# A change to a kernel

A Trainium2 kernel in Tile. Each change is traced through the code before it is run; then its result is given, and at the end why.

## The inputs

From the reference program:

~~~python
D_MODEL = 1024
BATCH = 1
SEQ = 2048
DEPTH = 1
MIX_WIDTH = D_MODEL
ATTN_WIDTH = MIX_WIDTH // 2
SGU_WIDTH = MIX_WIDTH - ATTN_WIDTH
HEAD_DIM = 64
N_Q_HEADS = ATTN_WIDTH // HEAD_DIM
N_KV_HEADS = 2
Q_PER_KV = N_Q_HEADS // N_KV_HEADS
KV_WIDTH = N_KV_HEADS * HEAD_DIM
WINDOW = 128
BLOCK = 128
ROPE_THETA = 500000.0
ROT_DIM = HEAD_DIM // 4
SGU_CHUNK = 128
N_SGU_GROUPS = 4
SGU_GROUP_DIM = SGU_WIDTH // N_SGU_GROUPS
D_FF = -(-8 * D_MODEL // (3 * 256)) * 256
IN_WIDTH = ATTN_WIDTH + 2 * KV_WIDTH + 2 * SGU_WIDTH
LN_EPS = 1e-5
ALPHA = (2.0 * DEPTH) ** 0.25
BETA = (8.0 * DEPTH) ** -0.25
kernel_name = "hybrid_swa_sink_gmlp_deepnorm_block"
_drawn_inputs = setup_inputs
def setup_inputs(seed: int = 0) -> dict:
    key = jax.random.key(seed)
    ks = jax.random.split(key, 24)
    f32 = jnp.float32
    L = DEPTH
    def nrm(k, shape, scale):
        return jax.random.normal(k, shape, f32) * scale
    x = jax.random.normal(ks[0], (BATCH, SEQ, D_MODEL), f32)
    positions = jnp.broadcast_to(jnp.arange(SEQ, dtype=jnp.int32)[None, :], (BATCH, SEQ))
    col_scale = jnp.concatenate([
        jnp.ones((ATTN_WIDTH + KV_WIDTH,), f32),
        jnp.full((KV_WIDTH,), BETA, f32),
        jnp.full((2 * SGU_WIDTH,), BETA, f32)])
    w_in = nrm(ks[1], (L, D_MODEL, IN_WIDTH), D_MODEL ** -0.5) * col_scale
    return {
        "x": x,
        "positions": positions,
        "ln_in_g": 1.0 + nrm(ks[2], (D_MODEL,), 0.02),
        "ln_in_b": nrm(ks[3], (D_MODEL,), 0.02),
        "w_in": w_in,
        "b_in": nrm(ks[4], (L, IN_WIDTH), 0.02),
        "attn_sinks": nrm(ks[5], (L, N_Q_HEADS), 0.5),
        "sgu_ln_g": 1.0 + nrm(ks[6], (L, SGU_WIDTH), 0.02),
        "sgu_ln_b": nrm(ks[7], (L, SGU_WIDTH), 0.02),
        "sgu_w": nrm(ks[8], (L, N_SGU_GROUPS, SGU_CHUNK, SGU_CHUNK), 0.5 * SGU_CHUNK ** -0.5),
        "sgu_b": 1.0 + nrm(ks[9], (L, N_SGU_GROUPS, SGU_CHUNK), 0.1),
        "w_out": nrm(ks[10], (L, MIX_WIDTH, D_MODEL), BETA * MIX_WIDTH ** -0.5),
        "b_out": nrm(ks[11], (L, D_MODEL), 0.02),
        "ln_mix_g": 1.0 + nrm(ks[12], (L, D_MODEL), 0.02),
        "ln_mix_b": nrm(ks[13], (L, D_MODEL), 0.02),
        "w_gate": nrm(ks[14], (L, D_MODEL, D_FF), BETA * D_MODEL ** -0.5),
        "w_up": nrm(ks[15], (L, D_MODEL, D_FF), BETA * D_MODEL ** -0.5),
        "w_down": nrm(ks[16], (L, D_FF, D_MODEL), BETA * D_FF ** -0.5),
        "ln_ffn_g": 1.0 + nrm(ks[17], (L, D_MODEL), 0.02),
        "ln_ffn_b": nrm(ks[18], (L, D_MODEL), 0.02),
    }
def setup_inputs(seed=0):
    import zlib
    import numpy as np
    out = dict(_drawn_inputs(seed))
    spreads = {}
    factors = {'ln_in_g': 2.76,
     'ln_in_b': 2.896,
     'b_in': 6.45,
     'attn_sinks': 64.0,
     'sgu_ln_g': 64.0,
     'sgu_ln_b': 64.0,
     'sgu_b': 4.612,
     'b_out': 11.341,
     'ln_mix_g': 7.935,
     'ln_mix_b': 7.599,
     'ln_ffn_g': 8.228,
     'ln_ffn_b': 8.338}
    for name, (base, spread) in spreads.items():
        noise = np.random.default_rng([zlib.crc32(name.encode()), seed]).standard_normal(out[name].shape)
        drawn = base * np.exp(spread * noise) if base else spread * noise
        out[name] = __import__('jax').numpy.asarray(drawn.astype(out[name].dtype))
    for name, factor in factors.items():
        out[name] = (out[name] * factor).astype(out[name].dtype)
    return out
~~~

## The kernel

This version passes the check below. Parts that the changes do not touch are left out, as marked.

~~~python
from contextlib import ExitStack
import concourse.bass as bass
import concourse.tile as tile
from concourse import mybir
from concourse.masks import make_identity
from concourse._compat import with_exitstack
F32 = mybir.dt.float32
F32R = mybir.dt.float32r
I32 = mybir.dt.int32
U32 = mybir.dt.uint32
AF = mybir.ActivationFunctionType
ALU = mybir.AluOpType
PSUM = bass.MemoryType.PSUM
MAN = {mybir.EngineType.Pool}
DRAM = bass.MemoryType.DRAM
P = 128
S = 2048
D = 1024
NT = S // P
KT = D // P
NQ = 8
NKV = 2
G = NQ // NKV
HD = 64
ROT = 16
HALF = ROT // 2
ATTN = 512
QKV = 768
SGW = 512
NH = SGW // P
DFF = 2816
NF = DFF // P
ALPHA = 2.0 ** 0.25
EPS = 1e-5
NEG = -1e30
SCALE = HD ** -0.5
HTOK = S // 2
HTT = HTOK // P
THETA = 500000.0
GROUPS = ((0, 6), (6, 8), (14, 8))
PI_SAFE = 3.1415925
HALF_PI = 1.5707963267948966
INV_2PI = 0.15915494309189535
MAGIC = 12582912.0
def f32b(ap):
    return ap.bitcast(F32)
def two_pi_parts():
    import math
    from fractions import Fraction
    rest = Fraction("6.283185307179586476925286766559005768394")
    parts = []
    for _ in range(3):
        m, e = math.frexp(float(rest))
        q = Fraction(math.floor(m * 2 ** 11)) * Fraction(2) ** (e - 11)
        parts.append(float(q))
        rest -= q
    return parts + [float(rest)]
@with_exitstack
def hybrid_block(ctx, tc, x, pos, ln_col, ln_in_g, ln_in_b, wqkv, wsu, wsv, b_qkv, b_su, b_sv, sinks,
# ... lines 60 to 62 left out
    V, A, PL, PE, SP = nc.vector, nc.scalar, nc.gpsimd, nc.tensor, nc.sync
    def pool(stack, name, bufs, **kw):
        return stack.enter_context(tc.tile_pool(name=name, bufs=bufs, reuse_waits="tile", **kw))
    dram = pool(ctx, "dram", 1, space=DRAM)
    mixd = [[dram.tile([P, NH, P], F32, name=f"mix_{i}_{j}") for j in range(2)] for i in range(NT)]
    hTd = [dram.tile([P, 2, KT, 2, P], F32, name=f"hTd_{i}") for i in range(NT // 2)]
    t2d = dram.tile([P, 4, 512], F32, name="t2d")
    hd = [dram.tile([P, D], F32, name=f"hd_{i}") for i in range(NT)]
    vd_ = [dram.tile([P, SGW], F32, name=f"vd_{i}") for i in range(NT)]
    zd = [dram.tile([P, D], F32, name=f"zd_{i}") for i in range(NT)]
    h2d = [dram.tile([P, D], F32, name=f"h2d_{i}") for i in range(NT)]
    h2T = [dram.tile([P, KT, 512], F32, name=f"h2T_{i}") for i in range(NT // 4)]
    aD = [[dram.tile([P, n, HTOK], F32, name=f"aD_{f}_{h}") for h in range(2)] for f, n in GROUPS]
    tD = {nm: dram.tile([P, 4, n, 512], F32, name=f"tD_{nm}")
          for nm, n in [("h0", 4)] + [(f"d{g}", GROUPS[g][1] // 2) for g in range(len(GROUPS))]}
    accd = [[dram.tile([P, D], F32, name=f"accd_{g}_{i}") for i in range(NT)]
            for g in range(len(GROUPS) - 1)]
    fpos = {f0 + e: (g, e) for g, (f0, n) in enumerate(GROUPS) for e in range(n)}
    base = pool(ctx, "base", 1)
    small = pool(ctx, "small", 3)
    front = ExitStack()
    pst = ExitStack()
    bc = {q: pool(ctx, "bc_" + q, 1, side="right") for q in ("b22", "t3")}
    rawp = pool(front, "rawp", 4, side="right")
    bsvp = pool(front, "bsvp", 1, side="right")
    bsv = bsvp.tile([P, SGW], F32, name="bsv")
    wsp = bsvp.tile([P, NH, 2, P], F32R, name="wsp")
    ident = base.tile([P, P], F32, name="ident")
    make_identity(nc, ident)
    nhalf = base.tile([P, 1], F32, name="nhalf")
    V.memset(nhalf, -0.5)
    gcol = base.tile([P, NH], F32, name="gcol")
    bcol = base.tile([P, NH], F32, name="bcol")
    sucol = base.tile([P, NH], F32, name="sucol")
    mcol = base.tile([P, 2, KT], F32, name="mcol")
    lncol = base.tile([P, 2, KT], F32, name="lncol")
    xrs = base.tile([P, NT], F32, name="xrs")
    xnm = base.tile([P, NT], F32, name="xnm")
    def raw(name):
        return rawp.tile([P, D], F32, tag="raw", name=name)
    def bcast(row_ap, name, p=None, tag="cst"):
        t = (p or cst).tile([P, D], F32, tag=tag, name=name, **({"bufs": 1} if tag == "rq" else {}))
        SP.dma_start(t, row_ap.partition_broadcast(P))
        return t
    def moments(src, n=D, rs=None):
        c = n // 512
        st = small.tile([P, 2, 6], F32, tag="st", name="st")
        mv = small.tile([P, 2], F32, tag="mv", name="mv")
        ve = small.tile([P, 1], F32, tag="ve", name="ve")
        if rs is None:
            rs = small.tile([P, 1], F32, tag="rs", name="rs")
        for j in range(c):
            V.bn_stats(st[:, j, :], src[:, j * 512:(j + 1) * 512])
        V.bn_aggr(mv, st[:, :c, :])
        V.tensor_scalar(ve, mv[:, 1:2], EPS, None, ALU.add)
        PL.tensor_tensor(rs, ve, nhalf, ALU.pow)
        return mv[:, 0:1], rs
    def normalize(dst, src, n=D):
        mu, rs = moments(src, n)
        V.tensor_scalar(dst, src, mu, rs, ALU.subtract, ALU.mult)
    def x_stats(src, i):
        return moments(src, rs=xrs[:, i:i + 1])[0]
    def x_moments(src, i, mu=None):
        if mu is None:
            mu = x_stats(src, i)
        V.tensor_scalar(xnm[:, i:i + 1], mu, xrs[:, i:i + 1], -1.0, ALU.mult, ALU.mult)
    def x_normalize(t, i, eng=None):
        if eng is A:
            A.activation(t, t, AF.Identity, bias=xnm[:, i:i + 1], scale=xrs[:, i:i + 1])
        else:
            (eng or PL).tensor_scalar(t, t, xrs[:, i:i + 1], xnm[:, i:i + 1], ALU.mult, ALU.add)
    def affine(dst, z, g, b, eng=None):
        (eng or PL).tensor_tensor(dst, z, g, ALU.mult)
        (eng or PL).tensor_tensor(dst, dst, b, ALU.add)
    def ln_fused(dst, src, g, b, parts, store):
        mu, rs = moments(src)
        w = D // parts
        for j in range(parts):
            cs = slice(j * w, (j + 1) * w)
            V.scalar_tensor_tensor(dst[:, cs], src[:, cs], mu, g[:, cs], ALU.subtract, ALU.mult)
            V.scalar_tensor_tensor(dst[:, cs], dst[:, cs], rs, b[:, cs], ALU.mult, ALU.add)
            store(cs)
    def split_w(dst_hi, dst_lo, src, hi_eng, lo_eng):
        if hi_eng is A:
            A.activation(dst_hi, src, AF.Copy)
        else:
            hi_eng.tensor_copy(dst_hi, src)
        lo_eng.tensor_tensor(dst_lo, src, f32b(dst_hi), ALU.subtract)
    ps2 = pool(pst, "ps2", 2, space=PSUM)
    ps1 = pool(pst, "ps1", 4, space=PSUM)
    a1 = ExitStack()
    a1w = ExitStack()
    wqp = pool(a1w, "wqp", 1, side="right")
    cst = pool(a1w, "cst", 2, side="right")
    c1 = pool(a1, "c1", 1)
    wk = pool(a1, "wk", 2)
    xt = {}
    def load_x(i):
        t = raw(f"x{i}")
        SP.dma_start(t, x[i * P:(i + 1) * P, :])
        xt[i] = t
    posi = c1.tile([P, NT], I32, name="posi")
    load_x(0)
    load_x(1)
    SP.dma_start(lncol, ln_col)
    SP.dma_start(posi, pos)
    hT = {}
    def x_pair(m, between=None):
        for e in range(2):
            hT[2 * m + e] = wk.tile([P, 2, KT, P], F32R, tag="hT", bufs=3, name=f"hT{2 * m + e}")
        for c in range(2):
            if between and c:
                between()
            ps = ps2.tile([P, 2, 4, P], F32, tag="two", name=f"pst{m}_{c}")
            ks = slice(4 * c, 4 * c + 4)
            for k in range(4):
                for e in range(2):
                    PE.transpose(ps[:, e, k], xt[2 * m + e][:, (4 * c + k) * P:(4 * c + k + 1) * P],
                                 ident)
            for k in range(4):
                kk = 4 * c + k
                A.activation(ps[:, :, k], ps[:, :, k], AF.Identity, bias=lncol[:, 1, kk:kk + 1],
                             scale=lncol[:, 0, kk:kk + 1])
            for e in range(2):
                t = hT[2 * m + e]
                A.activation(t[:, 0, ks], ps[:, e], AF.Copy)
                V.tensor_tensor(t[:, 1, ks], ps[:, e], f32b(t[:, 0, ks]), ALU.subtract)
        for e in range(2):
            SP.dma_start(hTd[m][:, :, :, e, :], f32b(hT[2 * m + e]))
    def x_gain(i):
        t = xt.pop(i)
        PL.tensor_tensor(t, t, g_in, ALU.mult)
        PL.tensor_tensor(t, t, bo, ALU.add)
        SP.dma_start(hd[i], t)
    wq = [wqp.tile([P, 2, QKV], F32R, name=f"wq{k}") for k in range(KT)]
    rwq = {}
    def load_wq(k):
        tag, bufs = (("pT", 2), ("pT", 2), ("hl", 2), ("hl", 2), ("qs", 2), ("qs", 2),
                     ("qT", 1), ("hT", 3))[k]
        rwq[k] = wk.tile([P, QKV], F32, tag=tag, bufs=bufs, name=f"rq{k}")
        SP.dma_start(rwq[k], wqkv[:, k, :])
    def split_wq(k, eng=None):
        split_w(wq[k][:, 0, :], wq[k][:, 1, :], rwq[k], eng or A, V)
    for k in range(KT):
        load_wq(k)
    load_x(2)
    load_x(3)
    bqkv = c1.tile([P, QKV], F32, name="bqkv")
    SP.dma_start(bqkv, b_qkv.partition_broadcast(P))
    sink = c1.tile([P, NQ], F32, name="sink")
    SP.dma_start(sink, sinks.partition_broadcast(P))
    nsink = c1.tile([P, NQ], F32, name="nsink")
    g_in = bcast(ln_in_g, "g_in")
    bo = bcast(ln_in_b, "bo")
    bot = bcast(b_out, "bot", wk, "rq")
    SP.dma_start(bsv, b_sv.partition_broadcast(P))
    SP.dma_start(sucol, b_su)
    SP.dma_start(gcol, sgu_g)
    SP.dma_start(bcol, sgu_b)
    SP.dma_start(mcol, mix_col)
    cos2 = c1.tile([P, NT, 2, HALF], F32, name="cos2")
    sin2 = c1.tile([P, NT, 2, HALF], F32, name="sin2")
    def rotary():
        inv = c1.tile([P, HALF], F32, name="inv")
        for j in range(HALF):
            PL.memset(inv[:, j:j + 1], THETA ** (-2.0 * j / ROT))
        posf = c1.tile([P, NT], F32, name="posf")
        V.tensor_copy(posf, posi)
        ang = c1.tile([P, NT, HALF], F32, name="ang")
        V.tensor_tensor(ang, posf.unsqueeze(2).broadcast_to([P, NT, HALF]),
                        inv.unsqueeze(1).broadcast_to([P, NT, HALF]), ALU.mult)
        kk = c1.tile([P, NT, HALF], F32, name="kk")
        kh = c1.tile([P, NT, HALF], F32R, name="kh")
        kl = c1.tile([P, NT, HALF], F32, name="kl")
        parts = two_pi_parts()
        for r in range(2):
            if r:
                yield
            V.tensor_scalar(kk, ang, INV_2PI, MAGIC, ALU.mult, ALU.add)
            V.tensor_scalar(kk, kk, -MAGIC, None, ALU.add)
            if r == 0:
                V.tensor_copy(kh, kk)
                V.tensor_tensor(kl, kk, f32b(kh), ALU.subtract)
            for j, c in enumerate(parts):
                if r == 0 and j < 3:
                    V.scalar_tensor_tensor(ang, f32b(kh), -c, ang, ALU.mult, ALU.add)
                    V.scalar_tensor_tensor(ang, kl, -c, ang, ALU.mult, ALU.add)
                else:
                    V.scalar_tensor_tensor(ang, kk, -c, ang, ALU.mult, ALU.add)
        V.tensor_scalar(ang, ang, PI_SAFE, -PI_SAFE, ALU.min, ALU.max)
        yield
        A.activation(sin2[:, :, 1, :], ang, AF.Sin)
        A.activation(kk, ang, AF.Abs)
        V.tensor_scalar(kk, kk, -1.0, HALF_PI, ALU.mult, ALU.add)
        A.activation(cos2[:, :, 0, :], kk, AF.Sin)
        V.tensor_copy(cos2[:, :, 1, :], cos2[:, :, 0, :])
        V.tensor_scalar(sin2[:, :, 0, :], sin2[:, :, 1, :], -1.0, None, ALU.mult)
    def res_bias():
        V.scalar_tensor_tensor(bo, bot, 1.0 / ALPHA, bo, ALU.mult, ALU.add)
    def qbias():
        V.tensor_scalar(nsink, sink, -1.0, None, ALU.mult)
    curm = c1.tile([P, P], F32, name="curm")
    PL.memset(curm, 1.0)
    PL.affine_select(curm, curm, pattern=[[-1, P]], compare_op=ALU.is_ge, fill=0.0,
                     base=0, channel_multiplier=1)
    curb = curm.bitcast(U32).unsqueeze(1).broadcast_to([P, G, P])
    kT = c1.tile([P, NKV, 2, 3, P], F32R, name="kT")
    vd, vf = {}, {}
    qTt = {}
    pproj = {}
    def inproj(i, c0, c1_, nm):
        ps = ps1.tile([P, 512], F32, tag="one", name=f"p{nm}{i}")
        t = hT[i]
        for k in range(KT):
            for n, (a, b) in enumerate(((0, 0), (0, 1), (1, 0))):
                PE.matmul(ps[:, :c1_ - c0], t[:, a, k, :], wq[k][:, b, c0:c1_],
                          start=(k == 0 and n == 0), stop=(k == KT - 1 and n == 2))
        pproj[i, nm] = ps
    qks = {}
    NR = NQ + 2 * NKV
    def kv_post(i):
        ps = pproj.pop((i, "kv"))
        t = wk.tile([P, NR * HD + P], F32, tag="qs", name=f"qkv{i}")
        kk = [v_.rearrange("p (g d) -> p g d", g=NKV).unsqueeze(2).broadcast_to([P, NKV, 2, HD])
              for v_ in (ps[:, :P], bqkv[:, ATTN:ATTN + P])]
        V.tensor_tensor(t[:, ATTN:NR * HD].rearrange("p (g e d) -> p g e d", g=NKV, e=2), *kk,
                        ALU.add)
        V.tensor_tensor(t[:, NR * HD:], ps[:, P:2 * P], bqkv[:, ATTN + P:], ALU.add)
        qks[i] = t
    def v_post(i):
        v = qks[i][:, NR * HD:]
        t = wk.tile([P, 2, NKV, 2, HD], F32R, tag="vd", bufs=3, name=f"vd{i}")
        src = [v]
        if i:
            dv = wk.tile([P, P], F32, tag="dv", bufs=1, name=f"dv{i}")
            V.tensor_tensor(dv, v, vf.pop(i - 1), ALU.subtract)
            src.append(dv)
        vf[i] = v
        for c, v_ in enumerate(src):
            v_ = v_.rearrange("p (g d) -> p g d", g=NKV)
            A.activation(t[:, c, :, 0], v_, AF.Copy)
            V.tensor_tensor(t[:, c, :, 1], v_, f32b(t[:, c, :, 0]), ALU.subtract)
        vd[i] = t
    def q_post(i):
        ps = pproj.pop((i, "q"))
        t = qks[i]
        V.tensor_tensor(t[:, :ATTN], ps, bqkv[:, :ATTN], ALU.add)
        rot = t[:, :NR * HD].rearrange("p (h d) -> p h d", d=HD)[:, :, :ROT]
        rot = rot.rearrange("p h (a b) -> p h a b", a=2)
        t1 = wk.tile([P, NR, 2, HALF], F32, tag="rt1q", bufs=1, name=f"rt1_{i}")
        t2 = wk.tile([P, NR, 2, HALF], F32, tag="rt2q", bufs=1, name=f"rt2_{i}")
        cb = cos2[:, i].unsqueeze(1).broadcast_to([P, NR, 2, HALF])
        sb = sin2[:, i].unsqueeze(1).broadcast_to([P, NR, 2, HALF])
        V.tensor_tensor(t1, rot, cb, ALU.mult)
        V.tensor_tensor(t2, rot[:, :, ::-1, :], sb, ALU.mult)
        V.tensor_tensor(rot, t1, t2, ALU.add)
    def k_transpose(i):
        pk = ps1.tile([P, 512], F32, tag="one", name=f"pk{i}")[:, :NKV * P]
        for g in range(NKV):
            c = (NQ + 2 * g) * HD
            PE.transpose(pk[:, g * P:(g + 1) * P], qks[i][:, c:c + P], ident)
        pk = pk.rearrange("p (g t) -> p g t", g=NKV)
        r = i % 3
        A.activation(kT[:, :, 0, r, :], pk, AF.Copy)
        V.tensor_tensor(kT[:, :, 1, r, :], pk, f32b(kT[:, :, 0, r, :]), ALU.subtract)
    def q_transpose(i):
        pq = ps1.tile([P, 512], F32, tag="one", name=f"pq{i}")
        for j in range(NQ // 2):
            PE.transpose(pq[:, j * P:(j + 1) * P], qks[i][:, j * P:(j + 1) * P], ident)
        qks.pop(i)
        qT = wk.tile([P, 2, NQ // 2, P], F32R, tag="qT", bufs=1, name=f"qT{i}")
        own = [slice(e * HD, (e + 1) * HD) for e in range(2)]
        his = [qT[own[e], e].rearrange("p h t -> p (h t)") for e in range(2)]
        for e in range(2):
            A.activation(his[e], pq[own[e]], AF.Copy)
        for e in range(2):
            V.tensor_tensor(qT[own[1 - e], e].rearrange("p h t -> p (h t)"), pq[own[e]],
                            f32b(his[e]), ALU.subtract)
        qTt[i] = qT
    pr = {}
    def scores(i):
        qT = qTt.pop(i)
        r = i % 3
        blocks = slice(r, r + 1) if i == 0 else (slice(0, 3, 2) if r == 0 else slice(r - 1, r + 1))
        cur = 1 if r or i == 0 else 0
        mx = wk.tile([P, NQ], F32, tag="mx", name=f"mx{i}")
        nm = wk.tile([P, NQ], F32, tag="nm", name=f"nm{i}")
        sm = wk.tile([P, NQ], F32, tag="sm", name=f"sm{i}")
        es = wk.tile([P, NQ], F32, tag="es", name=f"es{i}")
        pbs = []
        for g in range(NKV):
            ps = ps2.tile([P, G, 2, P], F32, tag="two", name=f"ps{i}_{g}")
            pb = wk.tile([P, G, P], F32, tag="pb", bufs=3, name=f"pb{i}_{g}")
            for j in range(G):
                for a in range(2):
                    PE.matmul(ps[:, j, 1:] if i == 0 else ps[:, j], qT[:, j % 2, (g * G + j) // 2, :],
                              kT[:, g, a, blocks], start=(a == 0), stop=(a == 1))
            if i == 0:
                PL.memset(pb, NEG)
            else:
                A.activation(pb, ps[:, :, 1 - cur], AF.Copy)
            V.copy_predicated(pb, curb, ps[:, :, cur])
            gs = slice(g * G, (g + 1) * G)
            V.tensor_reduce(mx[:, gs], pb, op=ALU.max, axis=mybir.AxisListType.X)
            pbs.append(pb)
        V.scalar_tensor_tensor(nm, mx, -SCALE, nsink, ALU.mult, ALU.min)
        V.tensor_tensor(es, sink, nm, ALU.add)
        for h in range(NQ):
            pb = pbs[h // G][:, h % G, :]
            A.activation(pb, pb, AF.Exp, bias=nm[:, h:h + 1], scale=SCALE,
                         accum_out=sm[:, h:h + 1])
        A.activation(es, es, AF.Exp)
        pr[i] = (pbs, sm, es)
    def softmax(i):
        pbs, sm, es = pr[i]
        V.tensor_tensor(sm, sm, es, ALU.add)
        V.reciprocal(sm, sm)
        for g, pb in enumerate(pbs):
            gs = slice(g * G, (g + 1) * G)
            PL.tensor_tensor(pb, pb, sm[:, gs].unsqueeze(2).broadcast_to([P, G, P]), ALU.mult)
    pT = {}
    def p_transpose(i):
        for g, pb in enumerate(pr.pop(i)[0]):
            ps = ps1.tile([P, G * P], F32, tag="one", name=f"pt{i}_{g}")
            for j in range(G):
                PE.transpose(ps[:, j * P:(j + 1) * P], pb[:, j, :], ident)
            hl = wk.tile([P, 2, G * P], F32R, tag="hl", name=f"hl{i}_{g}")
            A.activation(hl[:, 0], ps, AF.Copy)
            V.tensor_tensor(hl[:, 1], ps, f32b(hl[:, 0]), ALU.subtract)
            t = wk.tile([P, 2, G * P], F32R, tag="pT", name=f"pT{i}_{g}")
            PL.affine_select(t.rearrange("p a (j t) -> p (a j) t", j=G),
                             f32b(hl).rearrange("p a (j t) -> p (a j) t", j=G),
                             pattern=[[0, 2 * G], [1, P]], compare_op=ALU.is_ge, fill=0.0,
                             base=0, channel_multiplier=-1)
            pT[i, g] = (hl, t)
    ats = {}
    def pv(i, g):
        if g == 0:
            ats[i] = wk.tile([P, NH, P], F32, tag="at", name=f"at{i}")
        at = ats[i]
        t = pT.pop((i, g))
        po = ps1.tile([P, G * P], F32, tag="one", name=f"po{i}_{g}")
# ... lines 405 to 411 left out
        lo = wk.tile([HD, G * P], F32, tag="plo", name=f"plo{i}_{g}")
        A.activation(lo, po[HD:P, :], AF.Copy)
        V.tensor_tensor(at[g * HD:(g + 1) * HD].rearrange("p k t -> p (k t)"), po[0:HD, :], lo,
                        ALU.add)
        if g == NKV - 1:
            SP.dma_start(mixd[i][0], ats.pop(i))
    wsvt = [bc[q].tile([P, 2, 4, SGW], F32R, tag="b", name=f"wsv_{q}") for q in ("b22", "t3")]
    wsv_t = [wsvt[k // 4][:, :, k % 4, :] for k in range(KT)]
    rsv = {}
    def load_wsv(j):
        rsv[j] = wk.tile([P, 2, SGW], F32, tag="pT" if j < 2 else "hl", name=f"rsv{j}")
        SP.dma_start(rsv[j], wsv[:, 2 * j:2 * j + 2, :])
    def split_wsv(j):
        t = wsvt[j // 2][:, :, 2 * (j % 2):2 * (j % 2) + 2]
        split_w(t[:, 0], t[:, 1], rsv.pop(j), A, V)
    GT = 2
    NG = NT // GT
    hTg = {}
    sgp = []
    def load_hT(gi):
        t = sgp[gi > 0 and gi % 2 == 0].tile([P, 2, KT, GT * P], F32R, name=f"hTg{gi}", tag="hTg")
        PL.dma_start(t, hTd[gi].rearrange("p a k e t -> p a k (e t)"))
        for i in range(gi * GT, (gi + 1) * GT):
            if i > 3:
                zf[i] = sgp[1].tile([P, SGW], F32, tag="zf", bufs=4, name=f"zf{i}")
                SP.dma_start(zf[i], vd_[i])
        hTg[gi] = t
    def load_h0(e):
        hT[NT + e] = wk.tile([P, 2, KT, P], F32R, tag="hT", bufs=3, name=f"h0_{e}")
        PL.dma_start(hT[NT + e], hTd[e // 2][:, :, :, e % 2, :])
    zf = {}
    rsu = []
    def load_rsu():
        for j in range(4):
            t = (sgp[0].tile([P, 2, SGW], F32, tag="rsu", name=f"rsu{j}") if j % 2 else
                 wk.tile([P, 2, SGW], F32, tag="rq", bufs=1, name=f"rsu{j}"))
            rsu.append(t)
            SP.dma_start(t, wsu[:, 2 * j:2 * j + 2, :])
    rwst = []
    def load_ws():
        rws = raw("rws").rearrange("p (a h t) -> p a h t", a=2, h=NH)
        SP.dma_start(rws[:, 0], wsT)
        SP.dma_start(rws[:, 1], bs.partition_broadcast(P))
        PL.affine_select(rws[:, 0], rws[:, 0], pattern=[[0, NH], [1, P]], compare_op=ALU.is_ge,
                         fill=0.0, base=0, channel_multiplier=-1)
        split_w(wsp[:, :, 0], wsp[:, :, 1], rws[:, 0], V, V)
        rwst.append(rws)
    wsu_t = []
    def load_wsu():
        for k in range(KT):
            t = sgp[0].tile([P, 2, SGW], F32R, tag=f"wsu{k}", name=f"wsu{k}")
            split_w(t[:, 0, :], t[:, 1, :], rsu[k // 2][:, k % 2, :], A, V)
            wsu_t.append(t)
    zz = {}
    pvs = {}
    def sgu_v_mm(i):
        t = hT.pop(NT + i if i < 4 else i)
        pv_ = ps1.tile([P, SGW], F32, tag="one", name=f"psv{i}")
        for k in range(KT):
            for n, (a, b) in enumerate(((0, 0), (0, 1), (1, 0))):
                PE.matmul(pv_, t[:, a, k, :], wsv_t[k][:, b, :],
                          start=(k == 0 and n == 0), stop=(k == KT - 1 and n == 2))
        pvs[i] = pv_
    def sgu_v_post(i):
        gv = (sgp[1].tile([P, SGW], F32, tag="zf", bufs=4, name=f"gv{i}") if 1 < i < 4 else
              wk.tile([P, SGW], F32, tag="gv", name=f"gv{i}"))
        V.tensor_tensor(gv, pvs.pop(i), bsv, ALU.add)
        A.activation(gv, gv, AF.Gelu)
        normalize(gv, gv, SGW)
        if i < 4:
            z_split(i, gv)
        else:
            SP.dma_start(vd_[i], gv)
    def z_split(i, src):
        if i < 2:
            z = rawp.tile([P, 2, SGW], F32R, tag="raw", name=f"z{i}")
        else:
            z = sgp[1].tile([P, 2, SGW], F32R, tag="z", bufs=2, name=f"z{i}")
        split_w(z[:, 0, :], z[:, 1, :], src, A, V)
        zz[i] = z
    uu = {}
    def sgu_u(gi, hh):
        t = hTg[gi] if hh == 0 else hTg.pop(gi)
        if gi == 0 and hh == 0:
            uu[gi] = raw("u0").rearrange("p (h t) -> p h t", h=NH)
        elif hh == 0:
            uu[gi] = up.tile([P, NH, GT * P], F32, tag="u", name=f"u{gi}")
        u = uu[gi]
        pu = ps1.tile([P, 2, GT * P], F32, tag="one", name=f"pu{gi}_{hh}")
        for j in range(2):
            h = 2 * hh + j
            hs = slice(h * P, (h + 1) * P)
            for k in range(KT):
                for n, (a, b) in enumerate(((0, 0), (1, 0), (0, 1))):
                    PE.matmul(pu[:, j, :], wsu_t[k][:, a, hs], t[:, b, k, :],
                              start=(k == 0 and n == 0), stop=(k == KT - 1 and n == 2))
        for j in range(2):
            h = 2 * hh + j
            A.activation(u[:, h, :], pu[:, j, :], AF.Gelu, bias=sucol[:, h:h + 1])
    def sgu_mix(gi):
        sg = up.tile([P, NH, GT, P], F32, tag="sg", name=f"sg{gi}")
        zs_ = [zz.pop(gi * GT + e) for e in range(GT)]
        for hh in range(NH // 2):
            pm = ps2.tile([P, 2, GT, 2, P], F32, tag="two", name=f"pm{gi}_{hh}")
            for j in range(2):
                h = 2 * hh + j
                hs = slice(h * P, (h + 1) * P)
                for e in range(GT):
                    for a in range(2):
                        PE.matmul(pm[:, j, e].rearrange("p b t -> p (b t)"), zs_[e][:, a, hs],
                                  wsp[:, h].rearrange("p b t -> p (b t)"),
                                  start=(a == 0), stop=(a == 1))
            for b in range(2):
                for j in range(2):
                    h = 2 * hh + j
                    o = sg[:, h] if b else cc[:, h, :].unsqueeze(1).broadcast_to([P, GT, P])
                    V.scalar_tensor_tensor(sg[:, h], pm[:, j, :, b, :], gcol[:, h:h + 1], o,
                                           ALU.mult, ALU.add)
        return sg
    def sgu_gate(gi, sg):
        s2 = sg.rearrange("p h e t -> p h (e t)")
        V.tensor_tensor(s2, s2, uu[gi], ALU.mult)
        for e in range(GT):
            PL.dma_start(mixd[gi * GT + e][1], sg[:, :, e, :])
    REST = (4, 6, 8, 10)
    KVC = (ATTN, QKV, "kv")
    QC = (0, ATTN, "q")
    a1m = ExitStack()
    a1m.enter_context(tc.manual_schedule(engines=MAN))
    a1s = ExitStack()
    a1s.enter_context(tc.manual_schedule(engines={mybir.EngineType.Activation,
                                                  mybir.EngineType.DVE}))
    mu0 = x_stats(xt[0], 0)
    mu1 = x_stats(xt[1], 1)
    x_moments(None, 0, mu0)
    x_normalize(xt[0], 0, A)
    x_moments(None, 1, mu1)
    x_normalize(xt[1], 1, V)
    split_wq(0)
    split_wq(1)
    split_wq(2, PL)
    split_wq(3, PL)
    def more_wq():
        split_wq(4, PL)
        split_wq(5, PL)
    x_pair(0, more_wq)
    split_wq(6)
    split_wq(7)
    for j in range(4):
        load_wsv(j)
    load_x(4)
    load_x(5)
    inproj(0, *KVC)
    inproj(0, *QC)
    mu2 = x_stats(xt[2], 2)
    mu3 = x_stats(xt[3], 3)
    x_moments(None, 2, mu2)
    x_normalize(xt[2], 2, A)
    x_moments(None, 3, mu3)
    x_normalize(xt[3], 3, V)
    inproj(1, *KVC)
    inproj(1, *QC)
    rt_ = rotary()
    next(rt_)
    x_pair(1, lambda: next(rt_))
    for _ in rt_:
        pass
    qbias()
    kv_post(0)
    v_post(0)
    q_post(0)
    k_transpose(0)
    q_transpose(0)
    kv_post(1)
    v_post(1)
    q_post(1)
    x_moments(xt[4], 4)
    x_moments(xt[5], 5)
    res_bias()
    for j in range(4):
        split_wsv(j)
    a1s.close()
    for i in range(4):
        xt.pop(i)
    x_normalize(xt[4], 4)
    for i in range(NT):
        if i + 3 == NT:
            load_h0(0)
        if i in REST:
            load_x(REST.index(i))
        scores(i)
        if i + 2 < NT:
            inproj(i + 2, *KVC)
        if i + 1 < NT:
            k_transpose(i + 1)
            q_transpose(i + 1)
        if i + 2 < NT:
            kv_post(i + 2)
            inproj(i + 2, *QC)
            softmax(i)
            q_post(i + 2)
        if i % 2 and i + 3 < NT:
            x_pair((i + 3) // 2)
        if 3 < i + 2 < NT:
            sgu_v_mm(i + 2)
        if i + 3 == NT:
            load_h0(1)
            a1w.close()
            a2w = ExitStack()
            sgp.append(pool(a2w, "sgr", 1, side="right"))
        if i + 2 == NT:
            load_rsu()
            load_hT(0)
            load_ws()
            sgu_v_mm(0)
            softmax(i)
        if i + 1 == NT:
            load_h0(2)
            sgu_v_post(0)
            sgu_v_mm(1)
            softmax(i)
            pv(i - 1, 0)
            pv(i - 1, 1)
            load_wsu()
            sgu_u(0, 0)
        if 0 < i and i + 5 < NT:
            x_moments(xt[i + 5], i + 5)
        p_transpose(i)
        if 0 < i < NT - 1:
            pv(i - 1, 0)
            pv(i - 1, 1)
        if i + 2 < NT:
            v_post(i + 2)
        if 3 < i + 2 < NT:
            sgu_v_post(i + 2)
        if i + 5 < NT:
            x_normalize(xt[i + 5], i + 5)
        if i % 2 and i + 3 < NT:
            x_gain(i + 3)
            x_gain(i + 4)
        if i in REST:
            e = REST.index(i)
            x_normalize(xt[e], e)
            x_gain(e)
        if i + 6 < NT:
            load_x(i + 6)
    load_h0(3)
    sgu_v_post(1)
    sgu_u(0, 1)
    sgu_v_mm(2)
    pv(NT - 1, 0)
    pv(NT - 1, 1)
    sgu_v_mm(3)
    a1.close()
    bc.update({q: pool(ctx, "bc_" + q, 1) for q in ("b11", "t1", "t2")})
    a2 = ExitStack()
    sgp.append(pool(a2, "sgl", 1))
    c2 = pool(a2, "c2", 1)
    up = pool(a2, "up", 2)
    cc = c2.tile([P, NH, P], F32, name="cc")
    def sgu_bias():
        rws = rwst[0]
        ones = c2.tile([P, P], F32, name="ones")
        V.memset(ones, 1.0)
        prs = ps1.tile([P, 512], F32, tag="one", name="prs")
        PE.matmul(prs, ones, rws[:, 0].rearrange("p h t -> p (h t)"), start=True, stop=True)
        for h in range(NH):
            V.scalar_tensor_tensor(cc[:, h, :], prs[:, h * P:(h + 1) * P], bcol[:, h:h + 1],
                                   rws[:, 1, h, :], ALU.mult, ALU.add)
    def wo_quarter(q, k0, n):
        kk, c = {"b11": (0, 0), "b12": (0, 1), "b21": (1, 0), "b22": (1, 1)}[q]
        r0 = (4 * kk + k0) * P
        return w_out[r0:r0 + n * P, c * 512:(c + 1) * 512].rearrange("(k p) c -> p k c", p=P)
    wo_t = {}
    def wo_early(k0):
        r = {}
        for q in ("b11", "b12", "b22"):
            r[q] = raw(f"rwo{q}{k0}").rearrange("p (k c) -> p k c", k=2)
            SP.dma_start(r[q], wo_quarter(q, k0, 2))
        for nm, d, a, b in (("b11", "b11", None, None), ("t1", "b11", "b12", "b11"),
                            ("t2", "b11", "b22", "b11"), ("t3", "b12", "b22", "b12"),
                            ("b22", "b22", None, None)):
            if a:
                V.tensor_tensor(r[d], r[a], r[b], ALU.subtract)
            if k0 == 0:
                wo_t[nm] = bc[nm].tile([P, 2, 4, 512], F32R, tag="b", name=f"{nm}t_o")
            t = wo_t[nm][:, :, k0:k0 + 2]
            split_w(t[:, 0], t[:, 1], r[d], A, V)
            if nm == "t2":
# ... lines 701 to 733 left out
    CHAIN = (("a11", "X", True), ("s1", "Z", True), ("s2", "X", False), ("s4", "Z", False),
             ("s3", "X", False), ("a12", "Y", True), ("a22", "X", False))
    TQ = ("t1", "t3", "t2", "t4")
    BOF = {"a11": "b11", "s1": "t1", "s2": "t2", "a12": "b21", "s3": "t3", "s4": "b22",
           "a22": "t4"}
    def raw8(name):
        return rp.tile([P, 2 * D], F32, tag="raw8", name=name)
    def split2(t, src, sl=None):
        hi, lo = (t[:, 0], t[:, 1]) if sl is None else (t[:, 0, sl], t[:, 1, sl])
        A.activation(hi, src, AF.Copy)
        V.tensor_tensor(lo, src, f32b(hi), ALU.subtract)
    class Left:
        def __init__(self, name, blocks, nk):
            self.name, self.b, self.nk, self.t, self.f = name, blocks, nk, {}, {}
        def temp(self, nm):
            t = st.tile([P, 4, P], F32, tag="s", name=f"{nm}_{self.name}")
            self.f[nm] = t[:, :self.nk, :]
            return self.f[nm]
        def make(self, p):
# ... lines 753 to 771 left out
            t = wr.tile([P, 2, 4, P], F32R, tag="w", name=f"w{p}_{self.name}")
            split2(t, s, slice(0, self.nk))
            self.t[p] = t
    class Right:
        def __init__(self, name, load, nk, pre=False):
            self.name, self.load, self.nk, self.t, self.r = name, load, nk, {}, {}
            self.pre = pre
        def get(self, q):
            if q not in self.r:
                t = raw8(f"{q}_{self.name}").rearrange("p (k t) -> p k t", k=4)[:, :self.nk, :]
                if q in TQ:
                    SP.dma_start(t, tD[self.name][:, TQ.index(q)])
                else:
                    self.load(q, t)
                self.r[q] = t
            return self.r[q]
        def fetch(self):
            for q in ("b11", "t1", "t2") if self.pre else ("b11", "b12", "b22"):
                self.get(q)
        def halves(self):
            return [slice(k, min(k + 2, self.nk)) for k in range(0, self.nk, 2)]
        def split(self, nm, src):
            t = bc[nm].tile([P, 2, 4, 512], F32R, tag="b", name=f"{nm}t_{self.name}")
            for ks in self.halves():
                A.activation(t[:, 0, ks], src[:, ks], AF.Copy)
                V.tensor_tensor(t[:, 1, ks], src[:, ks], f32b(t[:, 0, ks]), ALU.subtract)
            self.t[nm] = t
        def diff(self, dst, a, b):
            for ks in self.halves():
                V.tensor_tensor(dst[:, ks], a[:, ks], b[:, ks], ALU.subtract)
        def make(self, p):
            q, r = BOF[p], self.r
# ... lines 804 to 838 left out
    def combine(nm, load, k):
        t = raw8(f"tc_{nm}_{k}").rearrange("p (q t) -> p q t", q=4)
        for n, q in enumerate(("b11", "b12", "b22", "b21")):
            load(q, t[:, n:n + 1], slice(k, k + 1))
        V.tensor_tensor(t[:, 0], t[:, 1], t[:, 0], ALU.subtract)
        V.tensor_tensor(t[:, 1], t[:, 2], t[:, 1], ALU.subtract)
        V.tensor_tensor(t[:, 2], t[:, 2], t[:, 0], ALU.subtract)
        V.tensor_tensor(t[:, 3], t[:, 3], t[:, 2], ALU.subtract)
        PL.dma_start(tD[nm][:, :, k, :], t)
    def unit(name, nk, left, right, hooks, after=None):
        bank = {}
        for n, (p, x_, first) in enumerate(CHAIN):
            if first:
                bank[x_] = psf.tile([P, 512], F32, tag="f", name=f"{x_}_{name}")
# ... lines 853 to 861 left out
    def load_m(j):
        t = raw8(f"rm{j}").rearrange("p (e a c) -> p e a c", e=2, a=2)
        for e in range(2):
            for a in range(2):
                SP.dma_start(t[:, e, a], mixd[2 * j + e][a].rearrange("p k t -> p (k t)"))
        v = t.rearrange("p e a (k t) -> p e a k t", k=4)
        return Left(f"o{j}", (v[:, 0, 0], v[:, 0, 1], v[:, 1, 0], v[:, 1, 1]), 4)
    def o_right():
        r = Right("o", lambda q, t: SP.dma_start(t, wo_quarter(q, 0, 4)), 4)
        r.t.update(wo_t)
        r.get("b21")
        r.r["t2"] = raw8("t2_o").rearrange("p (k t) -> p k t", k=4)
        SP.dma_start(r.r["t2"], t2d)
        return r
    hacc, zs = {}, {}
    def load_h(j):
        hacc[j] = []
        for e in range(2):
            t = ot.tile([P, D], F32, tag="o", name=f"hb{j}_{e}")
            SP.dma_start(t, hd[2 * j + e])
            hacc[j].append(t)
    def add_block(ac, seen, first, e, c, ps):
        s = ac[e][:, c * 512:(c + 1) * 512]
        if first and (e, c) not in seen:
            V.scalar_tensor_tensor(s, s, ALPHA, ps, ALU.mult, ALU.add)
        else:
            V.tensor_tensor(s, ps, s, ALU.add)
        seen.add((e, c))
    def block_hooks(ac, first, done):
        seen = set()
        def add(e, c, ps):
            add_block(ac, seen, first, e, c, ps)
        def y(ps):
            add(0, 0, ps)
            done(0)
        def x4(ps):
            add(1, 0, ps)
            done(1)
        return {"a11": lambda ps: add(0, 0, ps), "s1": lambda ps: add(1, 1, ps),
                "s2": lambda ps: add(0, 1, ps), "s4": lambda ps: add(0, 1, ps),
                "s3": lambda ps: add(1, 1, ps), "a12": y, "a22": x4}
    def o_hooks(j):
        ac = hacc.pop(j)
        def done(e):
            i = 2 * j + e
            mu, rs = moments(ac[e])
            nmr = small.tile([P, 1], F32, tag="nmr", name=f"nmr{i}")
            V.tensor_scalar(nmr, mu, rs, -1.0, ALU.mult, ALU.mult)
            A.activation(ac[e], ac[e], AF.Identity, bias=nmr, scale=rs)
            PL.dma_start(zd[i], ac[e])
            zs[i] = ac[e]
        return block_hooks(ac, True, done)
    def z_transpose(i):
        z = zs.pop(i)
        for j in range(2):
            ps = psf.tile([P, 512], F32, tag="f", name=f"ph{i}_{j}")
            tr = trp.tile([P, 4, P], F32, tag="tr", name=f"tr{i}_{j}")
# ... lines 919 to 926 left out
    def z_affine(i):
        t = ot.tile([P, D], F32, tag="o", name=f"za{i}")
        SP.dma_start(t, zd[i])
        affine(t, t, fg[0], fg[1])
        PL.dma_start(h2d[i], t)
    def load_w(h, f):
        t = raw8(f"rw{h}_{f}").rearrange("p (a c) -> p a c", a=2)
        SP.dma_start(t[:, 0], w_gate[f])
        SP.dma_start(t[:, 1], w_up[f])
        v = t.rearrange("p a (b k c) -> p a b k c", b=2, k=4)
        return Left(f"{h}_{f}", (v[:, 0, 0], v[:, 0, 1], v[:, 1, 0], v[:, 1, 1]), 4)
    def h_load(h):
        def load(q, t, ks=slice(0, 4)):
            c, kk = {"b11": (0, 0), "b12": (1, 0), "b21": (0, 1), "b22": (1, 1)}[q]
            SP.dma_start(t, h2T[2 * h + c][:, 4 * kk + ks.start:4 * kk + ks.stop, :])
        return load
    def h_right(h):
        return Right(f"h{h}", h_load(h), 4, h == 0)
    def gu_hooks(h, f):
        v = {}
        def keep(nm, ps):
            if nm != "x2":
                t = ot.tile([P, 2, 512], F32, tag="o", name=f"{nm}_{h}_{f}")
                v[nm] = t[:, 0]
                if nm == "x1":
                    v["x2"], v["o"] = t[:, 1], t
            A.activation(v[nm], ps, AF.Copy)
        def add(nm, ps):
            V.tensor_tensor(v[nm], ps, v[nm], ALU.add)
        def y(ps):
            add("x1", ps)
            A.activation(v["x1"], v["x1"], AF.Silu)
        def z2(ps):
            add("x2", ps)
            A.activation(v["x2"], v["x2"], AF.Silu)
        def x3(ps):
            add("z1", ps)
            V.tensor_tensor(v["x2"], v["z1"], v["x2"], ALU.mult)
        def x4(ps):
            V.tensor_tensor(v["x1"], ps, v["x1"], ALU.mult)
            g, e = fpos[f]
            PL.dma_start(aD[g][h][:, e, :], v["o"].rearrange("p a t -> p (a t)"))
        return {"a11": lambda ps: keep("x1", ps), "s1": lambda ps: keep("z1", ps),
                "s2": lambda ps: keep("x2", ps), "a12": y, "s3": x3, "s4": z2, "a22": x4}
    def load_a(g, j):
        nk = GROUPS[g][1] // 2
        t = raw8(f"ra{g}_{j}").rearrange("p (e t) -> p e t", e=8)[:, :2 * nk]
        SP.dma_start(t, aD[g][j // 4][:, :, (j % 4) * 256:(j % 4 + 1) * 256])
        return Left(f"d{g}_{j}", (t[:, :nk, :P], t[:, nk:, :P], t[:, :nk, P:], t[:, nk:, P:]), nk)
    def d_load(g):
        f0, n = GROUPS[g]
        nk = n // 2
        def load(q, t, ks=slice(0, nk)):
            kk, c = {"b11": (0, 0), "b12": (0, 1), "b21": (1, 0), "b22": (1, 1)}[q]
            SP.dma_start(t, w_down[f0 + kk * nk + ks.start:f0 + kk * nk + ks.stop, :,
                                   c * 512:(c + 1) * 512].rearrange("f p c -> p f c"))
        return load
    def d_right(g):
        return Right(f"d{g}", d_load(g), GROUPS[g][1] // 2, True)
    dacc = {}
    def load_acc(g, j):
        dacc[g, j] = []
        for e in range(2):
            t = ot.tile([P, D], F32, tag="o", name=f"da{g}_{j}_{e}")
            SP.dma_start(t, (h2d if g == 0 else accd[g - 1])[2 * j + e])
            dacc[g, j].append(t)
    def d_hooks(g, j):
        ac = dacc.pop((g, j))
        def done(e):
            i = 2 * j + e
            if g + 1 < len(GROUPS):
                PL.dma_start(accd[g][i], ac[e])
            else:
                last = i == NT - 1
                ln_fused(ac[e], ac[e], fg[0], fg[1], 2 if last else 1,
                         lambda cs: PL.dma_start(out[i * P:(i + 1) * P, cs], ac[e][:, cs]))
        return block_hooks(ac, g == 0, done)
    units = [("o", 0, j) for j in range(NT // 2)]
    units += [("g", h, f) for h in range(2) for f in range(NF)]
    units += [("d", g, j) for g in range(len(GROUPS)) for j in range(NT // 2)]
    def load_left(u):
        return {"o": lambda _, j: load_m(j), "g": load_w, "d": load_a}[u[0]](*u[1:])
    def load_right(u):
        return {"o": lambda _: o_right(), "g": h_right, "d": d_right}[u[0]](u[1])
    def load_out(u):
        if u[0] == "o":
            load_h(u[2])
        elif u[0] == "d":
            load_acc(*u[1:])
    ORDER = [p for p, _, _ in CHAIN]
# ... lines 1017 to 1028 left out
    for n, u in enumerate(units):
# ... lines 1030 to 1036 left out
        def after(p):
            if not last:
                lefts[n + 1].make(p)
            if new:
                rights[n + 1].make(p)
            if u in forms and p in ("s2", "a12"):
                for nm, k in forms[u][p == "a12":][:1]:
                    combine(nm, h_load(0) if nm == "h0" else d_load(int(nm[1])), k)
            if 0 < n <= NT // 2 and p in ("s4", "a12"):
                z_transpose(2 * (n - 1) + (p == "a12"))
# ... lines 1047 to 1054 left out
        if not last:
            load_out(units[n + 1])
        hooks = {"o": lambda _, j: o_hooks(j), "g": gu_hooks, "d": d_hooks}[u[0]](*u[1:])
        nk = GROUPS[u[1]][1] // 2 if u[0] == "d" else 4
        unit("_".join(str(x_) for x_ in u), nk, lefts.pop(n), rights.pop(n), hooks, after)
        if n + 2 < len(units):
            lefts[n + 2] = load_left(units[n + 2])
def kernel(**inputs):
# ... lines 1063 to 1065 left out
    def arr(n):
        return np.asarray(inputs[n])
    def kp(w):
        return w.reshape(KT, P, -1).transpose(1, 0, 2)
# ... lines 1070 to 1073 left out
    data = {
        "x": arr("x")[0],
        "pos": arr("positions").reshape(NT, P).T,
        "ln_col": np.stack([arr("ln_in_g").reshape(KT, P).T, arr("ln_in_b").reshape(KT, P).T], 1),
        "ln_in_g": arr("ln_in_g"),
# ... lines 1079 to 1104 left out
    for name, a in data.items():
        a = np.ascontiguousarray(a)
        arrays[f"in_{name}"] = a
        args.append(nc.dram_tensor(f"in_{name}", a.shape, mybir.dt.from_np(a.dtype),
                                   kind="ExternalInput").ap())
    args.append(nc.dram_tensor("out_0", (S, D), F32, kind="ExternalOutput").ap())
# ... lines 1111 to 1115 left out
~~~

## The check

Each version is built for the chip and then run in the instruction-level simulator with its race detector on. The run must end, and the outputs must be finite and agree with the reference within bounds. A version can fail by a data race, a semaphore race, a deadlock, NaN or inf, wrong values, a read of memory that it has not written, or a refusal by the build. The simulator fills memory that was never written with NaN and refuses most reads of bytes that still belong to an earlier tile. Tile gives a tile its slot at its first write; tiles of one tag take their slots in the order in which the code first writes them, while other ready work may be reordered; a deadlock over slots is found when the kernel is built.

## Change 1, to the kernel above

~~~diff
--- before.py
+++ after.py
@@ -162,10 +162,10 @@
         SP.dma_start(t, x[i * P:(i + 1) * P, :])
         xt[i] = t
     posi = c1.tile([P, NT], I32, name="posi")
+    SP.dma_start(posi, pos)
     load_x(0)
     load_x(1)
     SP.dma_start(lncol, ln_col)
-    SP.dma_start(posi, pos)
     hT = {}
     def x_pair(m, between=None):
         for e in range(2):
@@ -184,8 +184,9 @@
                 A.activation(ps[:, :, k], ps[:, :, k], AF.Identity, bias=lncol[:, 1, kk:kk + 1],
                              scale=lncol[:, 0, kk:kk + 1])
             for e in range(2):
+                A.activation(hT[2 * m + e][:, 0, ks], ps[:, e], AF.Copy)
+            for e in range(2):
                 t = hT[2 * m + e]
-                A.activation(t[:, 0, ks], ps[:, e], AF.Copy)
                 V.tensor_tensor(t[:, 1, ks], ps[:, e], f32b(t[:, 0, ks]), ALU.subtract)
         for e in range(2):
             SP.dma_start(hTd[m][:, :, :, e, :], f32b(hT[2 * m + e]))
@@ -236,13 +237,12 @@
         kl = c1.tile([P, NT, HALF], F32, name="kl")
         parts = two_pi_parts()
         for r in range(2):
-            if r:
-                yield
             V.tensor_scalar(kk, ang, INV_2PI, MAGIC, ALU.mult, ALU.add)
             V.tensor_scalar(kk, kk, -MAGIC, None, ALU.add)
             if r == 0:
                 V.tensor_copy(kh, kk)
                 V.tensor_tensor(kl, kk, f32b(kh), ALU.subtract)
+                yield
             for j, c in enumerate(parts):
                 if r == 0 and j < 3:
                     V.scalar_tensor_tensor(ang, f32b(kh), -c, ang, ALU.mult, ALU.add)
@@ -307,6 +307,8 @@
         ps = pproj.pop((i, "q"))
         t = qks[i]
         V.tensor_tensor(t[:, :ATTN], ps, bqkv[:, :ATTN], ALU.add)
+    def q_rot(i):
+        t = qks[i]
         rot = t[:, :NR * HD].rearrange("p (h d) -> p h d", d=HD)[:, :, :ROT]
         rot = rot.rearrange("p h (a b) -> p h a b", a=2)
         t1 = wk.tile([P, NR, 2, HALF], F32, tag="rt1q", bufs=1, name=f"rt1_{i}")
@@ -541,6 +543,8 @@
     a1s = ExitStack()
     a1s.enter_context(tc.manual_schedule(engines={mybir.EngineType.Activation,
                                                   mybir.EngineType.DVE}))
+    rt_ = rotary()
+    next(rt_)
     mu0 = x_stats(xt[0], 0)
     mu1 = x_stats(xt[1], 1)
     x_moments(None, 0, mu0)
@@ -555,8 +559,6 @@
         split_wq(4, PL)
         split_wq(5, PL)
     x_pair(0, more_wq)
-    split_wq(6)
-    split_wq(7)
     for j in range(4):
         load_wsv(j)
     load_x(4)
@@ -565,31 +567,44 @@
     inproj(0, *QC)
     mu2 = x_stats(xt[2], 2)
     mu3 = x_stats(xt[3], 3)
+    split_wq(6)
+    split_wq(7)
     x_moments(None, 2, mu2)
     x_normalize(xt[2], 2, A)
     x_moments(None, 3, mu3)
     x_normalize(xt[3], 3, V)
+    next(rt_)
+    def first_post():
+        kv_post(0)
+        q_post(0)
+        v_post(0)
+    x_pair(1, first_post)
     inproj(1, *KVC)
     inproj(1, *QC)
-    rt_ = rotary()
-    next(rt_)
-    x_pair(1, lambda: next(rt_))
+    inproj(2, *KVC)
+    inproj(2, *QC)
+    kv_post(1)
+    q_post(1)
     for _ in rt_:
         pass
     qbias()
-    kv_post(0)
-    v_post(0)
-    q_post(0)
+    q_rot(0)
     k_transpose(0)
     q_transpose(0)
-    kv_post(1)
     v_post(1)
-    q_post(1)
+    q_rot(1)
+    scores(0)
+    kv_post(2)
+    q_post(2)
+    k_transpose(1)
+    q_transpose(1)
     x_moments(xt[4], 4)
     x_moments(xt[5], 5)
-    res_bias()
+    softmax(0)
+    q_rot(2)
     for j in range(4):
         split_wsv(j)
+    res_bias()
     a1s.close()
     for i in range(4):
         xt.pop(i)
@@ -599,17 +614,19 @@
             load_h0(0)
         if i in REST:
             load_x(REST.index(i))
-        scores(i)
-        if i + 2 < NT:
-            inproj(i + 2, *KVC)
-        if i + 1 < NT:
-            k_transpose(i + 1)
-            q_transpose(i + 1)
-        if i + 2 < NT:
-            kv_post(i + 2)
-            inproj(i + 2, *QC)
-            softmax(i)
-            q_post(i + 2)
+        if i:
+            scores(i)
+            if i + 2 < NT:
+                inproj(i + 2, *KVC)
+            if i + 1 < NT:
+                k_transpose(i + 1)
+                q_transpose(i + 1)
+            if i + 2 < NT:
+                kv_post(i + 2)
+                inproj(i + 2, *QC)
+                softmax(i)
+                q_post(i + 2)
+                q_rot(i + 2)
         if i % 2 and i + 3 < NT:
             x_pair((i + 3) // 2)
         if 3 < i + 2 < NT:
~~~

### Trace

1. The diff, hunk by hunk.
   - The `posi` load moves ahead of `load_x(0)`, on the SP queue.
   - `x_pair`: both Copy activations come first, then both subtractions; tag `hT`, PSUM tag `two`.
   - `rotary`: the first `yield` moves to just after `kl`, inside `r == 0`.
   - `q_post` is split into `q_post` (bias add) and `q_rot` (tags `rt1q`, `rt2q`).
   - `rt_ = rotary(); next(rt_)` moves before `x_stats(xt[0], 0)`.
   - `split_wq(6)` and `split_wq(7)` leave the place after `x_pair(0, more_wq)`.
   - They reappear after `mu3`. `first_post` is run inside `x_pair(1)`; `inproj(2)`, `scores(0)`, `softmax(0)`, `kv_post(2)`, `q_post(2)`, `q_rot(2)` and the transposes of block 1 enter the prologue (tags `one`, `qs`, `qT`, `pb`, `vd`).
   - The loop body skips its first part at `i = 0` and calls `q_rot(i + 2)`.

2. `posi`. It is written by `SP.dma_start(posi, pos)` before `V.tensor_copy(posf, posi)` in `rotary`, whose first step now runs after all loads have been issued in code order. The reader follows the writer, and both go through tracked tiles, so this is closed.

3. `x_pair`. For each `e`, `t[:, 1, ks]` reads `t[:, 0, ks]`, which the first loop has written for both values of `e`. The same `ps[:, e]` is read by ScalarE and VectorE; Tile serializes two engines on one bank, as before. Values are unchanged.

4. `rotary`. Trip r=0 writes `kk`, `kh` and `kl`, then yields. The second `next` runs the four parts of r=0, all of r=1 and the clip, then stops at the second `yield`. The `for _ in rt_` loop finishes `sin2` and `cos2`. `q_rot(0)` follows that loop, so the tables have been written by its first read.

5. Does the moved `split_wq(6)` / `split_wq(7)` still precede every reader of `wq[6]` and `wq[7]`? The new order of calls is: `split_wq(0)` to `split_wq(3)`, then `x_pair(0, more_wq)`, which splits 4 and 5, then `load_wsv`, `load_x(4)`, `load_x(5)`, `inproj(0, *KVC)`, `inproj(0, *QC)`, `mu2`, `mu3`, and only then `split_wq(6)` and `split_wq(7)`.
   `inproj` runs `for k in range(KT)` with KT = 8, and at k = 6 and k = 7 it issues `PE.matmul(..., t[:, a, k, :], wq[k][:, b, c0:c1_], ...)`.
   So the matmuls of `inproj(0, "kv")` at k = 6 and 7, three each, and the same six of `"q"`, name `wq[6]` and `wq[7]`, both halves `b`.

6. Who else writes those bytes under that name? `wq = [wqp.tile(...) for k in range(KT)]` only names the tiles. `load_wq(k)` writes `rwq[k]`, which is a different tile in `wk`. The only writes to `wq[k]` are in `split_w(wq[k][:, 0, :], wq[k][:, 1, :], ...)`. No memset exists for `wqp` in the printed lines, so nothing has written `wq[6]` or `wq[7]` before `inproj(0)`.

7. Could the scheduler delay these matmuls until the splits? Dependencies are taken per instruction as it is traced, from the tile's access history. When the matmul is traced, `wq[6]` has no writer in its history, so no read-after-write edge exists. The later `split_wq(6)` gets a write-after-read edge instead: it must come after the matmuls. The order is therefore fixed the wrong way round on every schedule. PE is not under `manual_schedule`, but reordering cannot cross that edge.

8. What do the matmuls read? `wq6` and `wq7` have not been written in their slots. A tile gets its slot at its first write, which here comes after the read, so the read has no valid contents behind it. At the start of the kernel that space is unwritten, which the simulator holds as NaN and reports as a read of memory never written. NaN reaching `pproj[0, "kv"]` would be a consequence of the same read.

9. Does a slot deadlock found at build time come sooner?
   - Tag `hT`, 3 slots: `rq7`, `hT0`, `hT1`. `hT2` and `hT3` can take the slots of `rq7`, released by `split_wq(7)`, which precedes `x_pair(1)`, and of `hT0`, released by `inproj(0)` and its store. No cycle.
   - Tag `one`, 4 slots: kv0, q0, kv1, q1; kv2 and q2 reuse the slots freed by `kv_post(0)` and `q_post(0)` in `first_post`. `pk0` and `pq0` follow `kv_post(1)` and `q_post(1)`; `pk1` and `pq1` follow `kv_post(2)` and `q_post(2)`.
   - Tag `qs`, 2 slots: `qkv2` needs `qkv0`, whose last readers are `k_transpose(0)`, `q_transpose(0)` and `v_post(1)` through `vf.pop(0)`; all precede `kv_post(2)`.
   - Tag `qT`, 1 slot: `rq6`, `qT0`, `qT1`; `scores(0)` precedes `q_transpose(1)`.
   None of these closes a cycle.

10. Remaining prologue names. `qbias()` precedes `scores(0)`, so `nsink` is ready. `qks[0]` is popped in `q_transpose(0)`, after `v_post(0)` and `q_rot(0)`. At `i = 0` the loop still runs `p_transpose(0)` on `pr[0]`, with `softmax(0)` done, and `v_post(2)` on `qks[2]`. For `i = 1`, `scores(1)` finds `qTt[1]`, and `inproj(3)` finds `hT3`. These are consistent.

11. Weighing. The early read of `wq[6]` and `wq[7]` is certain on every schedule and sits in the first projection, before any output exists. The nearest alternative is that the builder itself rejects a read of a tile with no slot; NaN downstream is a later symptom. The forecast is a failure by a read of never-written memory.

Verdict before the run: it reads memory that it has not written, or goes out of bounds (chance of passing: 3 in 100).

### Result

The version read memory that it had not written, or went out of bounds.

~~~text
RuntimeError: Attempt to read data for sbuf tensor wq6_273 (id: 26) accessed memory that's uninitialized
~~~

## Trying a fix

Steps 5 to 7 found this fault: the message's `wq6_273` is `wq[6]`, read uninitialized by `inproj(0)` before `split_wq(6)`; `wq[7]` shares it. A repair must trace both splits first. Moving the projections, rather than the splits, keeps the intended VectorE and ScalarE order.

~~~diff
--- before.py
+++ after.py
@@ -564,10 +564,10 @@
     load_x(4)
     load_x(5)
-    inproj(0, *KVC)
-    inproj(0, *QC)
     mu2 = x_stats(xt[2], 2)
     mu3 = x_stats(xt[3], 3)
     split_wq(6)
     split_wq(7)
+    inproj(0, *KVC)
+    inproj(0, *QC)
     x_moments(None, 2, mu2)
     x_normalize(xt[2], 2, A)
~~~

All eight `wq` tiles are now written before the first projection, so its matmuls wait for the splits. `mu2`, `mu3` and the splits need nothing from `inproj(0)`, and `x_pair(1)` and `first_post` still follow it. The new risk is a slot fault in tags `one`, `hT`, `qs` or `qT`; the release order there closes no cycle, so a pass is likely. Chance of passing: 88 in 100.

The patched version passed the check.

The pass confirms that the first projection reads `wq` tiles already split, and that no slot fault lies in this prologue; the patched version was not run on a chip. The patch cures the fault and keeps the change's order on VectorE and ScalarE.

## Why change 1 failed

The rule comes from Tile's tracking: dependencies follow the access history as instructions are traced, so a read with no earlier writer gets no wait, and a later write is ordered behind it. Before the change, both splits stood ahead of `inproj(0, *KVC)`.

A chip would be harmed too (not run): TensorE would multiply by whatever bytes lie there, spoiling block 0's projection.

The trace in hindsight. Steps 5 to 7 decided it: the order of calls, the single writer of `wq[6]`, and the edge that runs the wrong way. The failing run settles step 11's alternative: the build went through and the read itself was refused.

Step 9 is true in "None of these closes a cycle" but short in its reach: it covers `hT`, `one`, `qs` and `qT`, while step 1 also lists `two`, `rt1q`, `rt2q`, `pb` and `vd`, which were never traced. Its list for `qT` also stops at `qT1`, though later blocks reuse that slot. The patched version keeps the rest of this prologue and passed, so no slot deadlock lies there.

Step 2 is false in "after all loads": `load_wsv(j)`, `load_x(4)` and `load_x(5)` are issued after the first `next(rt_)`. The `posi` load is not among them, so the step's conclusion stands.

To carry over. When a tile's write is moved later in a Tile kernel, or a read of it earlier, list every read of that tile that now comes before the write, loops over all k included; a read traced before the first write gets no wait.
